# A change to a kernel

A Trainium2 kernel in raw Bass. Each change is traced through the code before it is run; then its result is given, and at the end why.

## The inputs

From the reference program:

~~~python
D_MODEL = 1024
BATCH = 1
SEQ = 2048
DEPTH = 1
D_MIX = D_MODEL
CONV_WIDTH = D_MIX // 2
ATTN_WIDTH = D_MIX - CONV_WIDTH
HEAD_DIM = 64
N_ATTN_HEADS = ATTN_WIDTH // HEAD_DIM
CONV_K = 3
Q_BLOCK = 128
LN_EPS = 1e-5
DEEPNORM_ALPHA = (2.0 * DEPTH) ** 0.25
DEEPNORM_BETA = (8.0 * DEPTH) ** -0.25
PROJ_WIDTH = 4 * CONV_WIDTH + 4 * ATTN_WIDTH
kernel_name = "hymba_shortconv_stickbreaking_deepnorm"
_drawn_inputs = setup_inputs
def setup_inputs(seed: int = 0) -> dict:
    key = jax.random.key(seed)
    k_x, k_in, k_conv, k_out, k_g, k_b = jax.random.split(key, 6)
    x = jax.random.normal(k_x, (BATCH, SEQ, D_MODEL), jnp.float32)
    w_in = jax.random.normal(k_in, (DEPTH, D_MODEL, PROJ_WIDTH), jnp.float32) * (D_MODEL ** -0.5)
    conv_w = jax.random.normal(k_conv, (DEPTH, CONV_K, CONV_WIDTH), jnp.float32) * (CONV_K ** -0.5)
    w_out = jax.random.normal(k_out, (DEPTH, D_MIX, D_MODEL), jnp.float32) * (D_MIX ** -0.5) * DEEPNORM_BETA
    ln_gain = 1.0 + 0.05 * jax.random.normal(k_g, (DEPTH, D_MODEL), jnp.float32)
    ln_bias = 0.02 * jax.random.normal(k_b, (DEPTH, D_MODEL), jnp.float32)
    return {"x": x, "w_in": w_in, "conv_w": conv_w, "w_out": w_out,
            "ln_gain": ln_gain, "ln_bias": ln_bias}
def setup_inputs(seed=0):
    import zlib
    import numpy as np
    out = dict(_drawn_inputs(seed))
    spreads = {}
    factors = {'ln_bias': 2.702}
    for name, (base, spread) in spreads.items():
        noise = np.random.default_rng([zlib.crc32(name.encode()), seed]).standard_normal(out[name].shape)
        drawn = base * np.exp(spread * noise) if base else spread * noise
        out[name] = __import__('jax').numpy.asarray(drawn.astype(out[name].dtype))
    for name, factor in factors.items():
        out[name] = (out[name] * factor).astype(out[name].dtype)
    return out
~~~

## The kernel

This version passes the check below. Parts that the changes do not touch are left out, as marked.

~~~python
import math
import concourse.bass as bass
from concourse import mybir
from contextlib import ExitStack
F32 = mybir.dt.float32
F16 = mybir.dt.float16
ALU = mybir.AluOpType
ACT = mybir.ActivationFunctionType
SEQ, D_MODEL, PROJ = 2048, 1024, 4096
CONV_W = ATTN_W = 512
HEAD_DIM = 64
CONV_K = 3
LN_EPS = 1e-5
ALPHA = 2.0 ** 0.25
PART = 128
DCH = D_MODEL // PART
QT = 512
NQT = SEQ // QT
SUB = QT // PART
NTB = SEQ // PART
PAIRS = ATTN_W // PART
CUT = 60000.0
ROOT = 8.0
X_SCALE, W_SCALE, P_SCALE = 16.0, 512.0, 1024.0
# ... lines 25 to 27 left out
G_B, G_C, G_H, G_ZC, G_Q, G_K, G_V, G_ZA = range(8)
# ... lines 29 to 33 left out
    return out
BLOCKS = blocks_of_pair()
NB = len(BLOCKS)
SUMS_BEFORE = [sum(1 for _, b, _ in BLOCKS[:n] if b > 0) for n in range(NB + 1)]
SUMS = SUMS_BEFORE[NB]
# ... lines 39 to 75 stand in the diff
    mix_lo = nc.dram_tensor("mix_lo", [2 * PAIRS, PART, SEQ], F16, kind="Internal").ap()
    x_rows = x[0].rearrange("(i p) d -> i p d", p=PART)
    out_rows = out[0].rearrange("(i p) d -> i p d", p=PART)
    wo_rows = w_out[0].rearrange("(c p) n -> c p n", p=PART)
    with ExitStack() as ctx:
        def sb(name, shape, dt):
            return ctx.enter_context(nc.sbuf_tensor(name, shape, dt))
        def sem(name):
            return ctx.enter_context(nc.semaphore(name))
        xt_hi = sb("xt_hi", [PART, DCH, SEQ], F16)
        xt_lo = sb("xt_lo", [PART, DCH, SEQ], F16)
        w_raw = sb("w_raw", [PART, 2, DCH, PART], F32)
# ... lines 88 to 103 left out
        u_conv = sb("u_conv", [PART, CONV_K - 1 + SEQ], F32)
# ... lines 105 to 120 left out
        eps = sb("eps", [PART, 1], F32)
        w_scale = sb("w_scale", [PART, 1], F32)
        taps = sb("taps", [PART, PAIRS, CONV_K], F32)
        given = sb("given", [PART, 8], F32)
        stats = sb("stats", [PART, 2, 12], F32)
        mean_var = sb("mean_var", [PART, 2, 2], F32)
        log_var = sb("log_var", [PART, 2], F32)
        rstd = sb("rstd", [PART, 2], F32)
        arg = [ctx.enter_context(nc.psum_tensor(f"arg{i}", [PART, 2, QT], F32)) for i in range(2)]
        sums = ctx.enter_context(nc.psum_tensor("sums", [PART, QT], F32))
        o_acc = ctx.enter_context(nc.psum_tensor("o_acc", [PART, QT], F32))
# ... lines 132 to 145 stand in the diff
        NR = len(rows)
        consts_done = sem("consts_done")
        rows_done = sem("rows_done")
        taps_loaded = sem("taps_loaded")
        x_loaded = [sem(f"x_loaded{i}") for i in range(NX)]
        xh_done, xl_done = sem("xh_done"), sem("xl_done")
        w_loaded = [sem(f"w_loaded{i}") for i in range(2)]
        w_part = sem("w_part")
        w_ready = sem("w_ready")
        unit_done = sem("unit_done")
        proj_free = [sem(f"proj_free{i}") for i in range(2)]
        hi_done = sem("hi_done")
# ... lines 158 to 162 left out
        wt_done, wth_done, wtl_done = sem("wt_done"), sem("wth_done"), sem("wtl_done")
        pv_done = sem("pv_done")
        o_taken, omh_done, oml_done = sem("o_taken"), sem("omh_done"), sem("oml_done")
        om_stored = sem("om_stored")
        gate_in = sem("gate_in")
        u_done = sem("u_done")
        silu_done = sem("silu_done")
        y_step, gates_done, mixed, cmh_done, cml_done = (sem(n) for n in
                                                         ("y_step", "gates_done", "mixed", "cmh_done", "cml_done"))
        cm_stored = sem("cm_stored")
        wo_loaded = [sem(f"wo_loaded{i}") for i in range(2)]
        woh_done, wol_done = sem("woh_done"), sem("wol_done")
# ... lines 175 to 181 stand in the diff
        row_stored = [sem(f"row_stored{i}") for i in range(NR)]
        block = ctx.enter_context(nc.Block())
        ARG_CREDIT, PV_CREDIT, WTL_CREDIT, O_CREDIT, CML_CREDIT = 2, 2, 1, 1, 1
        STORE_CREDIT = 32
        N_CONSTS, N_ROWS = 8 + 3, 9
        units_mid, steps_mid = schedule(False)
        units_last, steps_last = schedule(True)
        def plan(last):
            return (units_last, steps_last) if last else (units_mid, steps_mid)
        def unit_ends(last):
            _, steps = plan(last)
            ends = [[] for _ in range(NB + 1)]
            for n, mine in enumerate(steps):
                ends[n] += [u for u, i in mine if i == PIECES - 1]
            return ends
        def end_of(last, unit):
# ... lines 198 to 205 stand in the diff
        def conv_events(n, last):
            first = end_of(last, LAST_UNIT_ZC) + 1
            gap = 1 if last else 2
            out = []
            for t in range(NQT):
                if min(first + gap * t, NB) == n:
                    out.append(("start", t))
                if min(first + gap * t + 1, NB) == n:
                    out.append(("finish", t))
            return sorted(out, key=lambda e: (e[1], e[0] == "finish"))
# ... lines 216 to 234 stand in the diff
            sp_eng.dma_start(w_raw[:, slot, :, :].rearrange("p c m -> p (c m)"), w_blocks[group, pair])\
                .then_inc(w_loaded[slot], 16)
        @block.sync
        def _(eng):
            load_group(eng, 0, 0, G_Q, 0)
            for k in range(NX):
                eng.dma_start(x_in[k], x_blocks[NTB - 1 - k]).then_inc(x_loaded[k], 16)
                if k == 1:
                    load_group(eng, 1, 1, G_K, 0)
            eng.wait_ge(w_ready, 1)
            load_group(eng, 2, 0, G_V, 0)
            eng.dma_start(taps[:, :, :], conv_taps_in).then_inc(taps_loaded, 16)
            for k in range(NX, NTB):
                if k == NX + 2:
                    eng.wait_ge(w_ready, 2)
                    load_group(eng, 3, 1, G_ZA, 0)
                eng.wait_ge(xh_done, k - NX + 1)
                eng.wait_ge(xl_done, k - NX + 1)
                eng.dma_start(x_in[k % NX], x_blocks[NTB - 1 - k]).then_inc(x_loaded[k % NX], 16)
            eng.wait_ge(w_ready, 3)
            load_group(eng, 4, 0, G_C, 0)
# ... lines 256 to 268 stand in the diff
                            eng.wait_ge(w_ready, p * 8 + (g - 2 + 1))
                            load_group(eng, g, g % 2, GROUPS[j + 1], p + (1 if j + 1 >= 5 else 0))
                    for what, t in conv_events(n, last):
                        if what == "start":
                            continue
                        eng.wait_ge(cml_done, p * NQT + (t + 1 + CML_CREDIT))
# ... lines 275 to 305 stand in the diff
        def _(pe):
            mm = nc.tensor.matmul
# ... lines 308 to 314 stand in the diff
                            for a, b in ((xt_hi, w_hi), (xt_hi, w_lo), (xt_lo, w_hi)):
                                prods.append((slice(s * PART, (s + 1) * PART), a[:, d, tok], b[:, slot, d, :],
                                              d == 0 and a is xt_hi and b is w_hi,
                                              d == DCH - 1 and a is xt_lo))
                else:
                    tok = slice(t * QT, (t + 1) * QT)
# ... lines 321 to 325 left out
                return prods
            def unit_piece(p, index, unit, piece, wait_weights):
                prods = unit_products(unit)
                size = len(prods) // PIECES
                bank = (N_FIRST + index) % 2
# ... lines 331 to 336 stand in the diff
                for cols, lhs, rhs, start, stop in prods[piece * size:(piece + 1) * size]:
                    last = mm(proj[bank][:, cols], lhs, rhs, start=start, stop=stop)
                if piece == PIECES - 1:
                    last.then_inc(unit_done, 1)
            pe.wait_ge(consts_done, N_CONSTS)
            pe.wait_ge(rows_done, N_ROWS)
            for tile in range(NQT):
                if tile < NQT - 1:
                    pe.wait_ge(xl_done, (tile + 1) * SUB)
                    pe.wait_ge(xh_done, (tile + 1) * SUB)
                    for g in range(3):
                        i = 3 * tile + g
                        for piece in range(PIECES):
# ... lines 350 to 361 stand in the diff
                    for bank in range(2):
                        pe.wait_ge(proj_free[bank], p * (N_UNITS // 2) + (units_before + 1 - bank) // 2)
                def scores(n):
                    t, b, c0 = BLOCKS[n]
                    pe.wait_ge(wt_done, p * NB + (n - 2 + 1 + ARG_CREDIT))
# ... lines 367 to 371 left out
                    cols = slice(t * QT + c0, (t + 1) * QT)
# ... lines 373 to 383 left out
                def carried(n):
                    t, b, c0 = BLOCKS[n]
# ... lines 386 to 393 left out
                def sums_within(n):
                    t, b, c0 = BLOCKS[n]
                    pe.wait_ge(spl_done, p * NB + (n + 1))
                    carried(n)
                    first = b == SUB * (t + 1) - 1
# ... lines 399 to 410 left out
                def values(n):
                    t, b, c0 = BLOCKS[n]
                    pe.wait_ge(wtl_done, p * NB + (n + 1 + WTL_CREDIT))
                    first = b == SUB * (t + 1) - 1
# ... lines 415 to 423 left out
                for n in range(NB):
                    half = (len(steps[n]) + 1) // 2
# ... lines 426 to 429 left out
                    pieces(steps[n][half:])
                    if n >= 1:
                        values(n - 1)
                pieces(steps[NB])
                values(NB - 1)
# ... lines 435 to 451 stand in the diff
        def high_place(unit):
            group, t, _ = unit
            tok = slice(t * QT, (t + 1) * QT)
            if group == G_V:
                return (v_hi[:, t * SUB:(t + 1) * SUB, :].rearrange("p s c -> p (s c)"),
                        v_lo[:, t * SUB:(t + 1) * SUB, :].rearrange("p s c -> p (s c)"))
            return (q_hi[:, tok], q_lo[:, tok]) if group == G_Q else (k_hi[:, tok], k_lo[:, tok])
        def first_hi(act, i):
            act.wait_ge(unit_done, i + 1)
            nc.scalar.activation(high_place(UNITS_FIRST[i])[0], proj[i % 2][:, :], ACT.Copy, scale=PROJ_SCALE)\
                .then_inc(hi_done, 1)
        def hi_count(u):
            return u + 1 if u < 3 else 3 + (u - len(UNITS_IN)) + 1
        def take_unit(act, p, u, unit):
# ... lines 466 to 472 stand in the diff
                nc.scalar.activation(high_place(unit)[0], proj[bank][:, :], ACT.Copy, scale=PROJ_SCALE)\
                    .then_inc(hi_done, 1)
                return
# ... lines 476 to 485 stand in the diff
        def _(act):
            act.wait_ge(consts_done, N_CONSTS)
            nc.scalar.preload_act_table_set(TABLES)
            for k in range(NTB):
                act.wait_ge(x_loaded[k % NX], 16 * (k // NX + 1))
                blk = NTB - 1 - k
                nc.scalar.activation(xt_hi[:, :, blk * PART:(blk + 1) * PART],
                                     x_in[k % NX].rearrange("p (c t) -> p c t", t=PART),
# ... lines 494 to 499 stand in the diff
                def softplus_terms(n):
                    c0 = BLOCKS[n][2]
                    e = sp[:, n % 2, :, c0:QT]
                    act.wait_ge(min_done, p * NB + (n + 1))
                    nc.scalar.activation(e, e, ACT.Exp).then_inc(exp1_done, 1)
                    act.wait_ge(exp1_done, p * NB + (n + 1))
                    nc.scalar.activation(e, e, ACT.Ln, bias=1.0).then_inc(ln_done, 1)
                softplus_terms(0)
                for n in range(NB + 1):
                    if n < NB:
                        c0 = BLOCKS[n][2]
                        act.wait_ge(sp_done, p * NB + (n + 1))
# ... lines 512 to 515 left out
                        act.wait_ge(arg_ready, p * NB + (n + 1))
                        act.wait_ge(wtl_done, p * NB + (n + WTL_CREDIT))
                        nc.scalar.activation(wt[:, :, c0:QT], arg[n % 2][:, :, c0:QT], ACT.Exp,
                                             bias=p_bias[:, :], scale=1.0 / ROOT).then_inc(wt_done, 1)
                        act.wait_ge(wt_done, p * NB + (n + 1 + ARG_CREDIT))
                        act.wait_ge(pv_done, p * NB + (n - 2 + 1 + PV_CREDIT))
                        nc.scalar.activation(wt_hi[:, n % 2, :, c0:QT], wt[:, :, c0:QT], ACT.Copy)\
                            .then_inc(wth_done, 1)
                    for u in ends[n]:
                        take_unit(act, p, u, units[u])
# ... lines 526 to 548 stand in the diff
            nc.vector.scalar_tensor_tensor(out=lo, in0=proj[i % 2][:, :], scalar=PROJ_SCALE, in1=hi, op0=ALU.mult,
                                           op1=ALU.subtract).then_inc(proj_free[i % 2], 1)
        @block.vector
        def _(dve):
            stt = nc.vector.scalar_tensor_tensor
# ... lines 554 to 561 left out
            for k in range(NTB):
                dve.wait_ge(xh_done, k + 1)
                blk = NTB - 1 - k
                cols = slice(blk * PART, (blk + 1) * PART)
                stt(out=xt_lo[:, :, cols], in0=x_in[k % NX].rearrange("p (c t) -> p c t", t=PART),
# ... lines 567 to 572 stand in the diff
                def clamp(n):
                    c0 = BLOCKS[n][2]
                    dve.wait_ge(z_ready, p * NB + (n + 1))
                    nc.vector.tensor_scalar(sp[:, n % 2, :, c0:QT], arg[n % 2][:, :, c0:QT], 1.0 / ROOT, EXP_CLAMP,
                                            ALU.mult, ALU.min).then_inc(min_done, 1)
                def softplus_guard(n):
                    c0 = BLOCKS[n][2]
                    dve.wait_ge(ln_done, p * NB + (n + 1))
                    stt(out=sp[:, n % 2, :, c0:QT], in0=arg[n % 2][:, :, c0:QT], scalar=1.0 / ROOT,
                        in1=sp[:, n % 2, :, c0:QT], op0=ALU.mult, op1=ALU.max).then_inc(sp_done, 1)
                def softplus_low(n):
                    c0 = BLOCKS[n][2]
                    dve.wait_ge(sph_done, p * NB + (n + 1))
                    nc.vector.tensor_tensor(sp_lo[:, :, c0:QT], sp[:, n % 2, :, c0:QT], sp_hi[:, :, c0:QT],
                                            ALU.subtract).then_inc(spl_done, 1)
                def split_carry(n):
                    _, b, c0 = BLOCKS[n]
# ... lines 590 to 592 left out
                    nc.vector.tensor_scalar(carry_hi[:, c0:QT], sums[:, c0:QT], CUT, low_rows[:, :],
                                            ALU.min, ALU.mult).then_inc(chi_done, 1)
                    dve.wait_ge(chi_done, p * SUMS + (SUMS_BEFORE[n] + 1))
                    stt(out=carry[:, c0:QT], in0=sums[:, c0:QT], scalar=CUT, in1=carry_hi[:, c0:QT],
                        op0=ALU.min, op1=ALU.subtract).then_inc(carry_done, 1)
                def take(u):
                    group, t, _ = units[u]
# ... lines 600 to 612 stand in the diff
                        stt(out=lo, in0=proj[bank][:, :], scalar=PROJ_SCALE, in1=hi, op0=ALU.mult,
# ... lines 614 to 622 stand in the diff
                                            None, ALU.mult).then_inc(y_step, 1)
                    for j in (1, 0):
                        dve.wait_ge(y_step, p * (3 * NQT) + (3 * t + 2 - j))
                        stt(out=y_conv[:, :], in0=u_conv[:, base + j:base + j + QT], scalar=taps[:, bass.ds(p, 1), j],
                            in1=y_conv[:, :], op0=ALU.mult, op1=ALU.add).then_inc(y_step, 1)
                def conv_high(t):
                    dve.wait_ge(mixed, p * NQT + (t + 1))
                    dve.wait_ge(cm_stored, p * (32 * NQT) + (32 * t + STORE_CREDIT))
                    nc.vector.tensor_copy(cm_hi[:, :], y_conv[:, :]).then_inc(cmh_done, 1)
                def take_output(t):
                    k = NQT - 1 - t
                    n = next(m for m, tt in TILE_END.items() if tt == t)
                    dve.wait_ge(pv_done, p * NB + (n + 1 + PV_CREDIT))
                    if k == 0:
                        dve.wait_ge(silu_done, p * 2 + 1)
                    dve.wait_ge(om_stored, p * (32 * NQT) + (32 * k + STORE_CREDIT))
                    stt(out=o_gated[:, :], in0=o_acc[:, :], scalar=1.0 / P_SCALE,
                        in1=z_attn[:, t * QT:(t + 1) * QT], op0=ALU.mult, op1=ALU.mult).then_inc(o_taken, 1)
                    dve.wait_ge(o_taken, p * NQT + (k + 1 + O_CREDIT))
                    nc.vector.tensor_copy(om_hi[:, :], o_gated[:, :]).then_inc(omh_done, 1)
                clamp(0)
# ... lines 644 to 652 stand in the diff
                    for what, t in conv_events(n, last):
                        (conv_taps if what == "start" else conv_high)(t)
                    if n - 1 in TILE_END:
                        take_output(TILE_END[n - 1])
                    for c in out_weights_at(n, last):
# ... lines 658 to 690 stand in the diff
            credits = [(wt_done, ARG_CREDIT), (pv_done, PV_CREDIT), (wtl_done, WTL_CREDIT), (o_taken, O_CREDIT),
                       (cml_done, CML_CREDIT), (om_stored, STORE_CREDIT), (cm_stored, STORE_CREDIT), (row_summed, 2)]
            for i, (what, n) in enumerate(credits):
# ... lines 694 to 700 stand in the diff
            for dst in (tri, future):
                nc.gpsimd.affine_select(out=dst[:, :], in_=dst[:, :], compare_op=ALU.is_ge, fill=0.0, **below)\
                    .then_inc(consts_done, 1)
            for dst, value in ((root_id, ROOT),):
                nc.gpsimd.affine_select(out=dst[:, :], in_=dst[:, :], compare_op=ALU.not_equal, fill=value, **below)\
                    .then_inc(consts_done, 1)
            def split_weights(slot, raw, loaded, ready_before):
# ... lines 708 to 715 left out
                nc.gpsimd.tensor_tensor(lo, w, hi, ALU.subtract).then_inc(w_ready, 1)
            for g in range(4):
                split_weights(g, g % 2, 16 * (g // 2 + 1), 2 * (g + 1))
            def pair_pool(p, last):
                splits = split_steps(last)
                for n in range(NB + 1):
                    if n < NB:
                        c0 = BLOCKS[n][2]
                        pool.wait_ge(wth_done, p * NB + (n + 1))
                        nc.gpsimd.tensor_tensor(wt_lo[:, n % 2, :, c0:QT], wt[:, :, c0:QT],
# ... lines 726 to 732 stand in the diff
                        tok = slice((NQT - 1 - t) * QT, (NQT - t) * QT)
                        if what == "start":
                            if t == 0:
                                pool.wait_ge(silu_done, p * 2 + 2)
                            nc.gpsimd.tensor_tensor(b_gate[:, tok], b_gate[:, tok], z_conv[:, tok], ALU.mult)\
                                .then_inc(gates_done, 1)
                            pool.wait_ge(gates_done, p * NQT + (t + 1))
                            pool.wait_ge(y_step, p * (3 * NQT) + 3 * (t + 1))
# ... lines 741 to 755 left out
def kernel(**inputs):
# ... lines 757 to 770 left out
    for name, laid in laid_out.items():
        a = _np.ascontiguousarray(laid)
        arrays[f"in_{name}_dram"] = a
        args.append(nc.dram_tensor(f"in_{name}_dram", a.shape, _mybir.dt.from_np(a.dtype), kind="ExternalInput").ap())
    shape, dtype = _OUT
    args.append(nc.dram_tensor("out_0_dram", shape, _mybir.dt.from_np(_np.dtype(dtype)), kind="ExternalOutput").ap())
# ... lines 777 to 779 left out
~~~

## The check

Each version is built for the chip and then run in the instruction-level simulator with its race detector on. The run must end, and the outputs must be finite and agree with the reference within bounds. A version can fail by a data race, a semaphore race, a deadlock, NaN or inf, wrong values, a read of memory that it has not written, or a refusal by the build. The simulator fills memory that was never written with NaN and refuses most reads of bytes that still belong to an earlier tile.

## Change 1, to the kernel above

~~~diff
--- before.py
+++ after.py
@@ -39,37 +39,50 @@
 TILE_END = {n: t for n, (t, b, _) in enumerate(BLOCKS) if b == 0}
 UNITS_IN = [(G_Q, 0, 0), (G_K, 0, 1), (G_V, 0, 2)]
 UNITS_IN += [(G_ZA, t, 3) for t in range(NQT)]
-for _g, _s in ((G_C, 0), (G_H, 1), (G_B, 2), (G_ZC, 3)):
-    UNITS_IN += [(_g, t, _s) for t in range(NQT)]
+UNITS_IN += [(_g, t, _s) for t in reversed(range(NQT)) for _g, _s in ((G_C, 0), (G_H, 1), (G_B, 2), (G_ZC, 3))]
 UNITS_NEXT = [(g, t, s) for t in (3, 2, 1) for g, s in ((G_Q, 0), (G_K, 1), (G_V, 2))]
 UNITS_FIRST = UNITS_NEXT
 N_FIRST, N_UNITS = len(UNITS_FIRST), len(UNITS_IN) + len(UNITS_NEXT)
+G_OUT = 8
+ROWS_EARLY = 2 * SUB
+UNITS_OUT = [(G_OUT, r, h) for r in range(ROWS_EARLY) for h in range(2)]
 PIECES = 6
 STEP_COST, FIRST_COST, TAIL_COST = 350, 500, 250
 LAST_UNIT_ZA, LAST_UNIT_ZC = 6, 22
-def schedule(last):
-    units = UNITS_IN + ([] if last else UNITS_NEXT)
-    pieces = [(u, i) for u in range(len(units)) for i in range(PIECES)]
-    cost = [QT - c0 + STEP_COST for _, _, c0 in BLOCKS] + [TAIL_COST]
-    cost[0] += FIRST_COST
-    total, done, at = sum(cost), 0, 0
-    share = 0.88 if last else 1.0
-    steps = []
-    for n in range(NB + 1):
-        done += cost[n]
-        want = min(len(pieces), round(len(pieces) * done / (total * share)))
-        mine = []
+FIRST_OF_GROUP = {3: 0, 7: 1, 8: 2, 9: 3, 10: 4, 23: 5, 24: 6, 25: 7}
+FREED_BY = {1: 0, 2: 1, 3: 2, 4: 6, 5: 19, 6: 20, 7: 21, 8: 22}
+LAST_UNIT_UPPER = 14
+STEPS_IN_LAST = (0, 15)
+STEPS_OUT_LAST = ((21, 29), (31, 40))
+def step_of_end(tile):
+    return max(m for m, t in TILE_END.items() if t == tile)
+def spread_over(pieces, first, last, steps):
+    cost = [QT - BLOCKS[n][2] + STEP_COST if n < NB else TAIL_COST for n in range(first, last + 1)]
+    if first == 0:
+        cost[0] += FIRST_COST
+    done, at = 0, 0
+    for n in range(first, last + 1):
+        done += cost[n - first]
+        want = round(len(pieces) * done / sum(cost))
         while at < want:
             u, _ = pieces[at]
-            if u >= len(UNITS_IN):
-                tile = units[u][1]
-                end = max(m for m, t in TILE_END.items() if t == tile)
-                if n < end + 2:
+            if len(UNITS_IN) <= u and last == NB and first == 0:
+                if n < step_of_end(UNITS_NEXT[u - len(UNITS_IN)][1]) + 2:
                     break
-            mine.append(pieces[at])
+            steps[n].append(pieces[at])
             at += 1
-        steps.append(mine)
     assert at == len(pieces)
+def schedule(last):
+    units = UNITS_IN + (UNITS_OUT if last else UNITS_NEXT)
+    pieces = [(u, i) for u in range(len(units)) for i in range(PIECES)]
+    steps = [[] for _ in range(NB + 1)]
+    if last:
+        n_in, n_tile = len(UNITS_IN) * PIECES, 2 * SUB * PIECES
+        spread_over(pieces[:n_in], *STEPS_IN_LAST, steps)
+        spread_over(pieces[n_in:n_in + n_tile], *STEPS_OUT_LAST[0], steps)
+        spread_over(pieces[n_in + n_tile:], *STEPS_OUT_LAST[1], steps)
+    else:
+        spread_over(pieces, 0, NB, steps)
     return units, steps
 def layer_program(nc, x, x_blocks, w_blocks, conv_taps_in, w_out, ln_gain, ln_bias, out):
     mix_hi = nc.dram_tensor("mix_hi", [2 * PAIRS, PART, SEQ], F16, kind="Internal").ap()
@@ -132,14 +145,9 @@
         proj = [ctx.enter_context(nc.psum_tensor(f"proj{i}", [PART, QT], F32)) for i in range(2)]
         x_in = [buf[:, h * D_MODEL:(h + 1) * D_MODEL] for buf in (b_gate, z_conv, z_attn) for h in range(2)]
         NX = len(x_in)
-        xth_flat = xt_hi[:, :, :].rearrange("p c t -> p (c t)")
-        xtl_flat = xt_lo[:, :, :].rearrange("p c t -> p (c t)")
-        WO = DCH * D_MODEL
-        wo_hi = xth_flat[:, 0:WO].rearrange("p (c n) -> p c n", c=DCH)
-        wo_lo = xtl_flat[:, 0:WO].rearrange("p (c n) -> p c n", c=DCH)
-        MX = DCH * QT
-        mx_hi = [xth_flat[:, WO + i * MX:WO + (i + 1) * MX].rearrange("p (c t) -> p c t", c=DCH) for i in range(2)]
-        mx_lo = [xtl_flat[:, WO + i * MX:WO + (i + 1) * MX].rearrange("p (c t) -> p c t", c=DCH) for i in range(2)]
+        UPPER = SEQ - D_MODEL
+        wo_hi, wo_lo = xt_hi[:, :, UPPER:SEQ], xt_lo[:, :, UPPER:SEQ]
+        mx_hi, mx_lo = ([xt[:, :, i * QT:(i + 1) * QT] for i in range(2)] for xt in (xt_hi, xt_lo))
         rows = [buf[:, h * D_MODEL:(h + 1) * D_MODEL] for buf in (b_gate, z_conv) for h in range(2)]
         gain = u_conv[:, 0:D_MODEL]
         bias = u_conv[:, D_MODEL:2 * D_MODEL]
@@ -175,7 +183,8 @@
         affine_loaded = sem("affine_loaded")
         mx_loaded = [sem(f"mx_loaded{i}") for i in range(2)]
         row_loaded = [sem(f"row_loaded{i}") for i in range(NR)]
-        row_scaled, sub_ready, row_summed = sem("row_scaled"), sem("sub_ready"), sem("row_summed")
+        mx_later = sem("mx_later")
+        sub_ready, row_summed = sem("sub_ready"), sem("row_summed")
         stats_done, var_done, log_done, rstd_done = (sem(n) for n in
                                                      ("stats_done", "var_done", "log_done", "rstd_done"))
         norm_step, row_done = sem("norm_step"), sem("row_done")
@@ -198,8 +207,7 @@
             return next(n for n, us in enumerate(unit_ends(last)) if unit in us)
         def split_steps(last):
             out = [[] for _ in range(NB + 1)]
-            freed_by = {1: 0, 2: 1, 3: 2, 4: 6, 5: 10, 6: 14, 7: 18, 8: 22}
-            for j, unit in freed_by.items():
+            for j, unit in FREED_BY.items():
                 if not last or j <= 4:
                     out[end_of(last, unit)].append(j)
             return out
@@ -216,19 +224,28 @@
         def out_weights_at(n, last):
             if not last:
                 return []
-            first = end_of(last, len(UNITS_IN) - 1) + 1
-            return [c for c in range(DCH) if min(first + c, NB) == n]
+            first = end_of(last, LAST_UNIT_UPPER) + 1
+            return [c for c in range(DCH) if first + c == n]
+        def rows_at(n, last):
+            return [units_last[u][1] for u in unit_ends(last)[n] if u >= len(UNITS_IN) and units_last[u][2] == 1] \
+                if last and 0 <= n <= NB else []
+        def taken_count(p, u):
+            return p * (N_UNITS // 2) + ((N_FIRST + u) // 2 + 1)
+        IN_UNITS_DONE = N_FIRST + N_UNITS * (PAIRS - 1) + len(UNITS_IN)
         GROUPS = [G_ZA, G_C, G_H, G_B, G_ZC, G_Q, G_K, G_V, G_ZA, G_C]
         def row_of(r):
             return (NQT - 1 - r // SUB) * SUB + r % SUB
         def load_mixed(eng, m):
             t, i = NQT - 1 - m, m % 2
+            eng.wait_ge(unit_done, IN_UNITS_DONE + (0 if m < 2 else 2 * SUB * (m - 1)))
+            if m == 3:
+                eng.wait_ge(mx_later, 32)
             stored = STORE_CREDIT + 32 * (NQT * (PAIRS - 1) + m + 1)
             eng.wait_ge(om_stored, stored)
             eng.wait_ge(cm_stored, stored)
             for src, dst in ((mix_hi, mx_hi[i]), (mix_lo, mx_lo[i])):
                 eng.dma_start(dst, src.rearrange("c p t -> p c t")[:, :, t * QT:(t + 1) * QT])\
-                    .then_inc(mx_loaded[i], 16)
+                    .then_inc(mx_loaded[i] if m < 2 else mx_later, 16)
         def load_row(eng, r, i):
             eng.dma_start(rows[i], x_rows[row_of(r)]).then_inc(row_loaded[i], 16)
         def load_group(sp_eng, g_index, slot, group, pair):
@@ -256,13 +273,6 @@
             def pair_stores(p, last):
                 splits = split_steps(last)
                 for n in range(NB + 1):
-                    for c in [] if n == NB else out_weights_at(n + 1, last):
-                        if c < 2:
-                            eng.wait_ge(w_ready, 3 + 8 * (PAIRS - 1) + 5)
-                        else:
-                            eng.wait_ge(wol_done, c - 1)
-                        eng.dma_start(w_raw[:, c % 2, :, :].rearrange("p c m -> p (c m)"), wo_rows[c])\
-                           .then_inc(wo_loaded[c % 2], 16)
                     for j in splits[n]:
                         if j + 1 <= (4 if last else 9) and j + 1 >= 2:
                             g = 3 + (j + 1)
@@ -275,31 +285,45 @@
                         t = NQT - 1 - t
                         eng.dma_start(mix_hi[p, :, t * QT:(t + 1) * QT], cm_hi[:, :]).then_inc(cm_stored, 16)
                         eng.dma_start(mix_lo[p, :, t * QT:(t + 1) * QT], cm_lo[:, :]).then_inc(cm_stored, 16)
-                    if last and ("finish", NQT - 1) in conv_events(n, last):
-                        eng.wait_ge(cm_stored, STORE_CREDIT + 32 * NQT * PAIRS)
-                        load_mixed(eng, 0)
-                        for i in range(NR):
-                            load_row(eng, i, i)
-                        for name, dst in ((ln_gain, gain), (ln_bias, bias)):
-                            eng.dma_start(dst, name[0:1, :].broadcast_to([PART, D_MODEL])).then_inc(affine_loaded, 16)
-                        load_mixed(eng, 1)
                     if n - 1 in TILE_END:
                         t = TILE_END[n - 1]
                         k = NQT - 1 - t
                         eng.wait_ge(oml_done, p * NQT + (k + 1))
                         eng.dma_start(mix_hi[p + PAIRS, :, t * QT:(t + 1) * QT], om_hi[:, :]).then_inc(om_stored, 16)
                         eng.dma_start(mix_lo[p + PAIRS, :, t * QT:(t + 1) * QT], om_lo[:, :]).then_inc(om_stored, 16)
-            for p in range(PAIRS):
-                pair_stores(p, p == PAIRS - 1)
-            for r in range(NTB):
-                i = r % NR
+                        if last:
+                            load_mixed(eng, k)
+                    for c in out_weights_at(n, last):
+                        if c == 0:
+                            eng.wait_ge(w_ready, 3 + 8 * (PAIRS - 1) + 5)
+                            load_out_weights(eng, 0)
+                            load_out_weights(eng, 1)
+                        if c + 2 < DCH:
+                            eng.wait_ge(wol_done, c + 1)
+                            load_out_weights(eng, c + 2)
+                    if last and ("finish", NQT - 1) in conv_events(n, last):
+                        eng.wait_ge(cm_stored, STORE_CREDIT + 32 * NQT * PAIRS)
+                        for i in range(NR):
+                            load_row(eng, i, i)
+                        for name, dst in ((ln_gain, gain), (ln_bias, bias)):
+                            eng.dma_start(dst, name[0:1, :].broadcast_to([PART, D_MODEL])).then_inc(affine_loaded, 16)
+                    for r in rows_at(n - 1, last):
+                        store_row(eng, r)
+            def load_out_weights(eng, c):
+                eng.dma_start(w_raw[:, c % 2, :, :].rearrange("p c m -> p (c m)"), wo_rows[c])\
+                    .then_inc(wo_loaded[c % 2], 16)
+            def store_row(eng, r):
                 eng.wait_ge(row_done, r + 1)
-                eng.dma_start(out_rows[row_of(r)], rows[i]).then_inc(row_stored[i], 16)
-                if r % SUB == SUB - 1 and r // SUB + 2 < NQT:
-                    load_mixed(eng, r // SUB + 2)
+                eng.dma_start(out_rows[row_of(r)], rows[r % NR]).then_inc(row_stored[r % NR], 16)
                 if r >= 1 and r - 1 + NR < NTB:
                     eng.wait_ge(row_stored[(r - 1) % NR], 16 * ((r - 1) // NR + 1))
                     load_row(eng, r - 1 + NR, (r - 1) % NR)
+            for p in range(PAIRS):
+                pair_stores(p, p == PAIRS - 1)
+            for r in rows_at(NB, True):
+                store_row(eng, r)
+            for r in range(ROWS_EARLY, NTB):
+                store_row(eng, r)
             for i in range(NR):
                 eng.wait_ge(row_stored[i], 16 * (NTB // NR))
         @block.tensor
@@ -308,7 +332,15 @@
             def unit_products(unit):
                 group, t, slot = unit
                 prods = []
-                if group == G_V:
+                if group == G_OUT:
+                    r, half = t, slot
+                    i, tok = r // SUB, slice(r % SUB * PART, (r % SUB + 1) * PART)
+                    for c in range(DCH):
+                        for a, b in ((mx_hi, wo_hi), (mx_hi, wo_lo), (mx_lo, wo_hi)):
+                            prods.append((slice(0, QT), a[i][:, c, tok], b[:, c, half * QT:(half + 1) * QT],
+                                          c == 0 and a is mx_hi and b is wo_hi,
+                                          c == DCH - 1 and a is mx_lo))
+                elif group == G_V:
                     for s in range(SUB):
                         tok = slice(t * QT + s * PART, t * QT + (s + 1) * PART)
                         for d in range(DCH):
@@ -331,6 +363,9 @@
                 if piece == 0:
                     if wait_weights is not None:
                         pe.wait_ge(w_ready, wait_weights)
+                    if unit[0] == G_OUT and unit[2] == 0 and unit[1] % SUB == 0:
+                        pe.wait_ge(wol_done, DCH)
+                        pe.wait_ge(mx_loaded[unit[1] // SUB], 32)
                     uses = (N_FIRST + index) // 2
                     if index >= 0 or uses > 0:
                         pe.wait_ge(proj_free[bank], p * (N_UNITS // 2) + uses)
@@ -350,12 +385,11 @@
                             unit_piece(0, i - N_FIRST, UNITS_FIRST[i], piece, g + 1 if tile == 0 else None)
             pe.wait_ge(xl_done, NTB)
             pe.wait_ge(xh_done, NTB)
-            first_of_group = {3: 0, 7: 1, 11: 2, 15: 3, 19: 4, 23: 5, 24: 6, 25: 7}
             def pair_products(p, last):
                 units, steps = plan(last)
                 def pieces(todo):
                     for u, i in todo:
-                        j = first_of_group.get(u)
+                        j = None if units[u][0] == G_OUT else FIRST_OF_GROUP.get(u)
                         weights = None if j is None else p * 8 + (3 + j + 1)
                         unit_piece(p, u, units[u], i, weights)
                 def taken(p, units_before):
@@ -435,17 +469,14 @@
             with pe.Fori(0, PAIRS - 1) as p:
                 pair_products(p, False)
             pair_products(PAIRS - 1, True)
-            pe.wait_ge(wol_done, DCH)
-            with pe.Fori(0, NQT // 2) as s2:
-                for k in range(2 * SUB):
-                    i, s = k // SUB, k % SUB
-                    if s == 0:
-                        pe.wait_ge(mx_loaded[i], s2 * 32 + 32)
-                    pe.wait_ge(row_summed, s2 * (2 * SUB) + (k - 2 + 1 + 2))
+            with pe.Fori(0, 2) as tile:
+                pe.wait_ge(mx_later, tile * 32 + 32)
+                for s in range(SUB):
+                    pe.wait_ge(row_summed, tile * SUB + (s - 2 + 1 + 2))
                     for half in range(2):
                         for c in range(DCH):
-                            for m, (a, b) in enumerate(((mx_hi[i], wo_hi), (mx_hi[i], wo_lo), (mx_lo[i], wo_hi))):
-                                last = mm(arg[k % 2][:, half, :], a[:, c, s * PART:(s + 1) * PART],
+                            for m, (a, b) in enumerate(((xt_hi, wo_hi), (xt_hi, wo_lo), (xt_lo, wo_hi))):
+                                last = mm(arg[s % 2][:, half, :], a[:, c, bass.ds(tile * QT + s * PART, PART)],
                                           b[:, c, half * QT:(half + 1) * QT],
                                           start=(c == 0 and m == 0), stop=(c == DCH - 1 and m == 2))
                     last.then_inc(sub_ready, 1)
@@ -466,7 +497,7 @@
             group, t, _ = unit
             bank = (N_FIRST + u) % 2
             tok = slice(t * QT, (t + 1) * QT)
-            if group == G_H:
+            if group in (G_H, G_OUT):
                 return
             act.wait_ge(unit_done, p * N_UNITS + (N_FIRST + u + 1))
             if group in (G_Q, G_K, G_V):
@@ -476,10 +507,10 @@
             dst = {G_ZA: z_attn[:, tok], G_B: b_gate[:, tok], G_ZC: z_conv[:, tok],
                    G_C: u_conv[:, CONV_K - 1 + t * QT:CONV_K - 1 + (t + 1) * QT]}[group]
             nc.scalar.activation(dst, proj[bank][:, :], ACT.Copy, scale=PROJ_SCALE).then_inc(proj_free[bank], 1)
-            if t == NQT - 1 and group in (G_ZA, G_ZC):
+            if u in (LAST_UNIT_ZA, LAST_UNIT_ZC):
                 gate = z_attn if group == G_ZA else z_conv
                 for bk, back in ((bank, 0), (1 - bank, 1)):
-                    act.wait_ge(proj_free[bk], p * (N_UNITS // 2) + ((N_FIRST + u - back) // 2 + 1))
+                    act.wait_ge(proj_free[bk], taken_count(p, u - back))
                 nc.scalar.activation(gate[:, :], gate[:, :], ACT.Silu).then_inc(silu_done, 1)
                 nc.scalar.preload_act_table_set(TABLES)
         @block.scalar
@@ -494,6 +525,13 @@
                                      ACT.Copy, scale=X_SCALE).then_inc(xh_done, 1)
                 if k >= SUB and k % SUB < 3:
                     first_hi(act, 3 * (k // SUB - 1) + k % SUB)
+            def deviation(act, i, count):
+                act.wait_ge(var_done, count)
+                nc.scalar.activation(log_var[:, i % 2:i % 2 + 1], mean_var[:, i % 2, 1:2], ACT.Ln,
+                                     bias=eps[:, :]).then_inc(log_done, 1)
+                act.wait_ge(log_done, count)
+                nc.scalar.activation(rstd[:, i % 2:i % 2 + 1], log_var[:, i % 2:i % 2 + 1], ACT.Exp,
+                                     scale=-0.5).then_inc(rstd_done, 1)
             def pair_activations(p, last):
                 units, _ = plan(last)
                 ends = unit_ends(last)
@@ -526,23 +564,19 @@
                     for c in out_weights_at(n, last):
                         act.wait_ge(wo_loaded[c % 2], 16 * (c // 2 + 1))
                         if c == 0:
-                            act.wait_ge(unit_done, N_FIRST + N_UNITS * (PAIRS - 1) + len(units_last))
+                            act.wait_ge(unit_done, N_FIRST + N_UNITS * (PAIRS - 1) + LAST_UNIT_UPPER + 1)
                         nc.scalar.activation(wo_hi[:, c, :], w_raw[:, c % 2, :, :].rearrange("p c m -> p (c m)"),
                                              ACT.Copy, scale=W_SCALE).then_inc(woh_done, 1)
+                    for r in rows_at(n - 1, last):
+                        deviation(act, r % NR, r + 1)
             with act.Fori(0, PAIRS - 1) as p:
                 pair_activations(p, False)
             pair_activations(PAIRS - 1, True)
-            with act.Fori(0, NQT // 2) as s2:
-                for k in range(2 * SUB):
-                    i = k % NR
-                    act.wait_ge(row_loaded[i], s2 * (16 * 2 * SUB // NR) + 16 * (k // NR + 1))
-                    nc.scalar.activation(rows[i], rows[i], ACT.Copy, scale=ALPHA).then_inc(row_scaled, 1)
-                    act.wait_ge(var_done, s2 * (2 * SUB) + (k + 1))
-                    nc.scalar.activation(log_var[:, k % 2:k % 2 + 1], mean_var[:, k % 2, 1:2], ACT.Ln,
-                                         bias=eps[:, :]).then_inc(log_done, 1)
-                    act.wait_ge(log_done, s2 * (2 * SUB) + (k + 1))
-                    nc.scalar.activation(rstd[:, k % 2:k % 2 + 1], log_var[:, k % 2:k % 2 + 1], ACT.Exp,
-                                         scale=-0.5).then_inc(rstd_done, 1)
+            for r in rows_at(NB, True):
+                deviation(act, r % NR, r + 1)
+            with act.Fori(0, 2) as tile:
+                for s in range(SUB):
+                    deviation(act, s, tile * SUB + (ROWS_EARLY + s + 1))
         def first_low(dve, i):
             dve.wait_ge(hi_done, i + 1)
             hi, lo = high_place(UNITS_FIRST[i])
@@ -567,6 +601,24 @@
                     scalar=X_SCALE, in1=xt_hi[:, :, cols], op0=ALU.mult, op1=ALU.subtract).then_inc(xl_done, 1)
                 if k >= SUB and k % SUB < 3:
                     first_low(dve, 3 * (k // SUB - 1) + k % SUB)
+            def row_statistics(i, count):
+                for half in range(2):
+                    nc.vector.bn_stats(stats[:, i % 2, 6 * half:6 * half + 6], rows[i][:, half * QT:(half + 1) * QT])\
+                        .then_inc(stats_done, 1)
+                dve.wait_ge(stats_done, count(2))
+                nc.vector.memset(given[:, 0:1], 0.0)
+                nc.vector.bn_aggr(mean_var[:, i % 2, :], stats[:, i % 2, :]).then_inc(var_done, 1)
+            def normalise(i, before):
+                if i == 0:
+                    dve.wait_ge(affine_loaded, 32)
+                dve.wait_ge(var_done, before(1) + 1)
+                dve.wait_ge(rstd_done, before(1) + 1)
+                nc.vector.tensor_scalar(rows[i], rows[i], mean_var[:, i % 2, 0:1], rstd[:, i % 2:i % 2 + 1],
+                                        ALU.subtract, ALU.mult).then_inc(norm_step, 1)
+                dve.wait_ge(norm_step, before(2) + 1)
+                nc.vector.tensor_tensor(rows[i], rows[i], gain, ALU.mult).then_inc(norm_step, 1)
+                dve.wait_ge(norm_step, before(2) + 2)
+                nc.vector.tensor_tensor(rows[i], rows[i], bias, ALU.add).then_inc(row_done, 1)
             def pair_vectors(p, last):
                 units, _ = plan(last)
                 ends = unit_ends(last)
@@ -600,13 +652,22 @@
                     bank = (N_FIRST + u) % 2
                     if group == G_H:
                         dve.wait_ge(unit_done, p * N_UNITS + (N_FIRST + u + 1))
-                        if t == 0:
-                            for bk in range(2):
-                                last_c = max(v for v in range(u) if (N_FIRST + v) % 2 == bk)
-                                dve.wait_ge(proj_free[bk], p * (N_UNITS // 2) + ((N_FIRST + last_c) // 2 + 1))
+                        dve.wait_ge(proj_free[1 - bank], taken_count(p, u - 1))
                         at = u_conv[:, CONV_K - 1 + t * QT:CONV_K - 1 + (t + 1) * QT]
                         stt(out=at, in0=proj[bank][:, :], scalar=PROJ_SCALE, in1=at, op0=ALU.mult, op1=ALU.mult)\
                             .then_inc(proj_free[bank], 1)
+                    elif group == G_OUT:
+                        r, half = units[u][1:]
+                        cols = slice(half * QT, (half + 1) * QT)
+                        dve.wait_ge(unit_done, p * N_UNITS + (N_FIRST + u + 1))
+                        if half == 0:
+                            dve.wait_ge(row_loaded[r % NR], 16 * (r // NR + 1))
+                        stt(out=rows[r % NR][:, cols], in0=rows[r % NR][:, cols], scalar=ALPHA * W_SCALE,
+                            in1=proj[bank][:, :], op0=ALU.mult, op1=ALU.add).then_inc(proj_free[bank], 1)
+                        if half == 1:
+                            dve.wait_ge(proj_free[1 - bank], taken_count(p, u - 1))
+                            dve.wait_ge(proj_free[bank], taken_count(p, u))
+                            row_statistics(r % NR, lambda per: per * (r + 1))
                     elif group in (G_Q, G_K, G_V):
                         dve.wait_ge(hi_done, p * 12 + (9 + hi_count(u)))
                         hi, lo = high_place(units[u])
@@ -614,9 +675,8 @@
                             op1=ALU.subtract).then_inc(proj_free[bank], 1)
                 def conv_taps(t):
                     if t == 0:
-                        for bk in range(2):
-                            last_h = max(v for v in range(15) if (N_FIRST + v) % 2 == bk)
-                            dve.wait_ge(proj_free[bk], p * (N_UNITS // 2) + ((N_FIRST + last_h) // 2 + 1))
+                        last_h = max(v for v, unit in enumerate(UNITS_IN) if unit[0] == G_H)
+                        dve.wait_ge(proj_free[(N_FIRST + last_h) % 2], taken_count(p, last_h))
                     dve.wait_ge(cml_done, p * NQT + (t + CML_CREDIT))
                     base = (NQT - 1 - t) * QT
                     nc.vector.tensor_scalar(y_conv[:, :], u_conv[:, base + 2:base + 2 + QT], taps[:, bass.ds(p, 1), 2],
@@ -644,9 +704,9 @@
                 for n in range(NB + 1):
                     if n < NB:
                         softplus_guard(n)
-                        softplus_low(n)
                         if n + 1 < NB:
                             clamp(n + 1)
+                        softplus_low(n)
                         split_carry(n)
                     for u in ends[n]:
                         take(u)
@@ -658,33 +718,23 @@
                         dve.wait_ge(woh_done, c + 1)
                         stt(out=wo_lo[:, c, :], in0=w_raw[:, c % 2, :, :].rearrange("p c m -> p (c m)"),
                             scalar=W_SCALE, in1=wo_hi[:, c, :], op0=ALU.mult, op1=ALU.subtract).then_inc(wol_done, 1)
+                    for r in rows_at(n - 1, last):
+                        normalise(r % NR, lambda per, r=r: per * r)
             with dve.Fori(0, PAIRS - 1) as p:
                 pair_vectors(p, False)
             pair_vectors(PAIRS - 1, True)
-            dve.wait_ge(affine_loaded, 32)
-            with dve.Fori(0, NQT // 2) as s2:
-                for k in range(2 * SUB):
-                    i = k % NR
-                    this = s2 * (2 * SUB) + (k + 1)
-                    dve.wait_ge(sub_ready, this)
-                    dve.wait_ge(row_scaled, this)
-                    stt(out=rows[i], in0=arg[k % 2][:, :, :].rearrange("p h n -> p (h n)"),
-                        scalar=1.0 / W_SCALE, in1=rows[i], op0=ALU.mult, op1=ALU.add).then_inc(row_summed, 1)
-                    dve.wait_ge(row_summed, s2 * (2 * SUB) + (k + 1 + 2))
-                    for half in range(2):
-                        nc.vector.bn_stats(stats[:, k % 2, 6 * half:6 * half + 6], rows[i][:, half * QT:(half + 1) * QT])\
-                            .then_inc(stats_done, 1)
-                    dve.wait_ge(stats_done, s2 * (4 * SUB) + 2 * (k + 1))
-                    nc.vector.memset(given[:, 0:1], 0.0)
-                    nc.vector.bn_aggr(mean_var[:, k % 2, :], stats[:, k % 2, :]).then_inc(var_done, 1)
-                    dve.wait_ge(var_done, this)
-                    dve.wait_ge(rstd_done, this)
-                    nc.vector.tensor_scalar(rows[i], rows[i], mean_var[:, k % 2, 0:1], rstd[:, k % 2:k % 2 + 1],
-                                            ALU.subtract, ALU.mult).then_inc(norm_step, 1)
-                    dve.wait_ge(norm_step, s2 * (4 * SUB) + (2 * k + 1))
-                    nc.vector.tensor_tensor(rows[i], rows[i], gain, ALU.mult).then_inc(norm_step, 1)
-                    dve.wait_ge(norm_step, s2 * (4 * SUB) + (2 * k + 2))
-                    nc.vector.tensor_tensor(rows[i], rows[i], bias, ALU.add).then_inc(row_done, 1)
+            for r in rows_at(NB, True):
+                normalise(r % NR, lambda per, r=r: per * r)
+            with dve.Fori(0, 2) as tile:
+                for s in range(SUB):
+                    dve.wait_ge(sub_ready, tile * SUB + (s + 1))
+                    dve.wait_ge(row_loaded[s], tile * 16 + 16 * (ROWS_EARLY // NR + 1))
+                    stt(out=rows[s], in0=rows[s], scalar=ALPHA * W_SCALE,
+                        in1=arg[s % 2][:, :, :].rearrange("p h n -> p (h n)"), op0=ALU.mult, op1=ALU.add)\
+                        .then_inc(row_summed, 1)
+                    dve.wait_ge(row_summed, tile * SUB + (s + 1 + 2))
+                    row_statistics(s, lambda per: tile * (SUB * per) + per * (ROWS_EARLY + s + 1))
+                    normalise(s, lambda per: tile * (SUB * per) + per * (ROWS_EARLY + s))
         @block.gpsimd
         def _(pool):
             below = dict(pattern=[[-1, PART]], base=0, channel_multiplier=1)
@@ -694,7 +744,7 @@
                 nc.gpsimd.memset(given[:, i:i + 1], 0.0).then_inc(what, n)
             fills = [(tri[:, :], -ROOT), (future[:, :], -CUT), (root_id[:, :], 0.0),
                      (ones[:, :], 1.0), (p_bias[:, :], math.log(P_SCALE)),
-                     (eps[:, :], LN_EPS), (w_scale[:, :], W_SCALE), (u_conv[:, 0:CONV_K - 1], 0.0)]
+                     (eps[:, :], LN_EPS * W_SCALE * W_SCALE), (w_scale[:, :], W_SCALE), (u_conv[:, 0:CONV_K - 1], 0.0)]
             for dst, value in fills:
                 nc.gpsimd.memset(dst, value).then_inc(consts_done, 1)
             pool.wait_ge(consts_done, len(fills))
@@ -726,7 +776,7 @@
                                                 wt_hi[:, n % 2, :, c0:QT], ALU.subtract).then_inc(wtl_done, 1)
                     for j in splits[n]:
                         g = 3 + j
-                        unit = {1: 0, 2: 1, 3: 2, 4: 6, 5: 10, 6: 14, 7: 18, 8: 22}[j]
+                        unit = FREED_BY[j]
                         pool.wait_ge(unit_done, p * N_UNITS + (N_FIRST + unit + 1))
                         split_weights(g % 4, g % 2, p * 64 + 16 * (g // 2 + 1), p * 16 + 2 * (g + 1))
                     for what, t in conv_events(n, last):
~~~

### Trace

1. The hunks in order.
- Unit order becomes C, H, B, ZC per tile, for t=3,2,1,0. `UNITS_OUT` adds 16 output units, and the schedule gets fixed step windows.
- `wo_hi/lo` move to columns 1024..2047 of `xt_hi/xt_lo`, and `mx_hi/lo` to 0..1023.
- `mx_later` is new and `row_scaled` is gone.
- `FREED_BY` replaces the two freeing tables. `out_weights_at` starts after unit 14.
- `load_mixed` gains a `unit_done` wait and the `mx_later` route.
- Sync: `load_mixed` moves to the tile ends, while weight loads, row loads and row stores move inside the steps.
- PE: `G_OUT` products in `proj`, then a two-tile tail into `arg`.
- ACT: `G_OUT` skipped, Silu keyed by unit number, `deviation` split out.
- DVE: H waits change, `G_OUT` rows are summed in `rows`, statistics and normalisation are split, and `clamp(n + 1)` precedes `softplus_low(n)`.
- Pool: `eps` is scaled by W_SCALE squared, and the table name changes.

2. Unit numbers. Q, K, V are 0..2 and ZA 3..6. C is 7,11,15,19; H is 8,12,16,20; B is 9,13,17,21; ZC is 10,14,18,22. `FIRST_OF_GROUP` gives 7,8,9,10 to j=1..4, hence g=4..7 and slots 0,1,2,3. These match the slots in `UNITS_IN`. Is a slot overwritten early? j=5 refills slot 0 after unit 19, the last C; j=6, 7 and 8 follow 20, 21 and 22. `FREED_BY` closes this.

3. Buffer overlay. Units 7..14 are the tiles t=3 and t=2, the last readers of columns 1024..2047 in the last pair. ACT waits for `LAST_UNIT_UPPER + 1` before writing `wo_hi`. DVE writes `wo_lo` after `woh_done`. The mixed loads write columns 0..1023 after `IN_UNITS_DONE` = 9 + 96 + 23 = 128 units. For m=2 the wait is 136, which covers rows 0..3, the readers of slot 0. For m=3 it is 144, which covers rows 4..7. The overlay is safe.

4. Bank counts. Unit 23 of the last pair uses bank (9+23)%2 = 0 and waits `proj_free[0]` for 48+16 = 64. Before it 128 units have run, 64 per bank. For H unit 8 (bank 1), DVE waits `proj_free[0]` for `taken_count(p, 7)` = 16p+9, which is the C unit of the same tile. That orders ACT's write to `u_conv` before the H multiply. Unit 22 (bank 1) and unit 21 (bank 0) gate the Silu in the same way. No fault here.

5. The blocks. `blocks_of_pair` is left out. The printed lines fix its shape: a tile starts at `b == SUB * (t + 1) - 1` and ends at `b == 0`, one `o_acc` serves one tile at a time, and `k = NQT - 1 - t` makes t=3 first. Tiles hold 16, 12, 8 and 4 blocks, so `TILE_END` is {15: 3, 27: 2, 35: 1, 39: 0} and NB is 40. The window ending at 40 agrees with `steps[NB]`.

6. The last pair's input units. 23*6 = 138 pieces go over steps 0..15. Step 15 costs at most 512+350 = 862. With diagonal c0 of 384, 256, 128, 0 the sum is 16*862 - 768 + 500 = 13524. After step 14, `want` is round(138*12662/13524) = 129. Unit 22 holds pieces 132..137, so it ends in step 15. A different arrangement of c0 would not move nine pieces out of that step.

7. The conv events. `first = end_of(last, LAST_UNIT_ZC) + 1` = 16 and the gap is 1. Starts are at 16,17,18,19 and finishes at 17,18,19,20. So `conv_events(16, True)` holds only ("start", 0), and ("finish", 0) is in `conv_events(17, True)`.

8. Sync at n=16 of the last pair. The conv loop meets only "start" and takes `continue`, so no `cm_stored` store is issued. Then `n - 1 in TILE_END` holds with t=3, k=0. Sync waits `oml_done`, issues the two attention stores, and runs `load_mixed(eng, 0)`. The wait on `unit_done` 128 can be met, since those units finish in step 15.

9. Can the next waits be met? `stored = STORE_CREDIT + 32 * (NQT * (PAIRS - 1) + m + 1)` = 32 + 32*13 = 448. For `om_stored`, twelve earlier tile stores give 384, the credit gives 32, and the two just issued give 32: total 448, met. For `cm_stored`, the credit 32 plus twelve conv tiles of pairs 0..2 at 32 each gives 416. The missing 32 come from `eng.dma_start(mix_hi[p, ...], cm_hi...)` and its low partner for conv event 0 of the last pair.

10. Who issues those two DMAs? The printed increments of `cm_stored` are the initial credit and the two stores in `pair_stores`, on this same sync engine, at n=17. They stand behind the `eng.wait_ge(cm_stored, 448)` of n=16 in one instruction stream. The Trainium skill's page on DMA says that a semaphore wait happens on the issuing sequencer before dispatch, so the later DMAs are never issued. Is there an earlier path for them? The removed code called `load_mixed(eng, 0)` only at ("finish", NQT-1), after a wait for every `cm_stored`. The new call has no such position. The wait at 448 stays at 416 for ever.

11. Effect on the others. With sync stopped, conv event 1 on DVE waits for `cm_stored` 448 before `conv_high`, and DVE stops there. PE also lacks `mx_loaded[0]`. No engine can release sync. This holds on every schedule.

12. Remaining places. The row sum uses ALPHA*512 times x plus a product scaled by 512, and `eps` is scaled by 512 squared, so the normalised result is unchanged. Its operands are one SBUF and one PSUM input on DVE, which is legal. `deviation` and `normalise` count r+1, which matches `var_done`. The tail sums wait for `row_loaded[s]` at 48 and then 64, the third and fourth loads of each buffer. `clamp(n + 1)` writes the other half of `sp` than the one `softplus_low(n)` reads. Whether PE issues `scores(n + 1)` before `sums_within(n)`, which waits for `spl_done`, is in left-out lines; if it did not, the result would also be a hang, and the verdict does not rest on it.

13. Weighing. Slots, overlay, bank counts and scaling close. The certain fault is the self-wait of sync at n=16 of the last pair: it needs `cm_stored` 448 while its own stores of n=17 would supply the last 32. Nothing met earlier in the printed lines fails. The forecast is a deadlock.

Verdict before the run: it deadlocks (chance of passing: 4 in 100).

### Result

The version deadlocked.

~~~text
DeadlockException: Deadlock detected!
simulate(): machine quiescent with 21 timeline(s) still parked — deadlock:
  core 0 I-242: parked on SemWait { wait: SyncWait { sync_type: semaphore, id: 146, ant_name: Some("cm_stored"), wait_mode: sem_ge_imm, wait_value: Some(448), wait_reg: None }, receive_overhead_ns: 0 }
  core 0 I-4347: parked on SemWait { wait: SyncWait { sync_type: semaphore, id: 125, ant_name: Some("spl_done"), wait_mode: sem_ge_imm, wait_value: Some(140), wait_reg: None }, receive_overhead_ns: 12 }
  core 0 I-6812: parked on SemWait { wait: SyncWait { sync_type: semaphore, id: 148, ant_name: Some("wo_loaded1"), wait_mode: sem_ge_imm, wait_value: Some(64), wait_reg: None }, receive_overhead_ns: 8 }
  core 0 I-8180: parked on SemWait { wait: SyncWait { sync_type: semaphore, id: 146, ant_name: Some("cm_stored"), wait_mode: sem_ge_imm, wait_value: Some(448), wait_reg: None }, receive_overhead_ns: 7 }
[cut]
~~~

## Trying a fix

Step 10 found this fault. I-242 is sync's wait on `cm_stored` for 448 in `load_mixed(eng, 0)` at n=16. The lines parked on 448, `spl_done` 140 and `wo_loaded1` 64 follow. The repair must issue tile 0's conv stores before that load.

~~~diff
--- before.py
+++ after.py
@@ -292,5 +292,5 @@
                         eng.dma_start(mix_hi[p + PAIRS, :, t * QT:(t + 1) * QT], om_hi[:, :]).then_inc(om_stored, 16)
                         eng.dma_start(mix_lo[p + PAIRS, :, t * QT:(t + 1) * QT], om_lo[:, :]).then_inc(om_stored, 16)
-                        if last:
+                        if last and k > 0:
                             load_mixed(eng, k)
                     for c in out_weights_at(n, last):
@@ -304,4 +304,5 @@
                     if last and ("finish", NQT - 1) in conv_events(n, last):
                         eng.wait_ge(cm_stored, STORE_CREDIT + 32 * NQT * PAIRS)
+                        load_mixed(eng, 0)
                         for i in range(NR):
                             load_row(eng, i, i)
~~~

At n=20 all conv stores are issued and `cm_stored` is 544, while `om_stored` has been able to reach 448 since n=16, so tile 0 loads before its first output unit at step 21. Tiles 1 to 3 load at n=28, 36 and 40, behind their conv stores. The counts of rows, `unit_done` and `mx_later` close. The main risk is a race or wrong value in the output steps, which the deadlock kept from running. Chance of passing: 80 in 100.

The patched version passed the check.

The run confirms that `load_mixed(eng, 0)` behind the conv stores frees sync and that the later steps hold; the patched version was not run on a chip. The patch cures the fault. Tile 0 now loads at n=20 behind `cm_stored` 544, though 448 would do, so the overlap from n=17 is given up. The place after the ("finish", 0) stores would keep it.

## Why change 1 failed

The deciding rule comes from the code's stream order and the Trainium skill's DMA page: a wait holds the issuing sequencer before dispatch, so an engine cannot wait for DMAs that stand later in its own stream. Before the change, the call stood at ("finish", NQT - 1), behind every conv store, and that position kept its waits satisfiable. A chip would hang too (not run).

The trace in hindsight. Steps 8 to 10 decided it and hold. Step 11 foresaw the DVE wait. The list in step 1 is loose: the output-weight loads and the first row loads were already inside the steps of `pair_stores`, and the change only moves them there. The step numbers in 6 rested on block offsets in left-out lines; the parked waits agree with them, since a DVE stopped in `conv_high(1)` at n=18 leaves `spl_done` one short of 140. The doubt in step 12 about `scores(n + 1)` and `spl_done` is settled: the patched version leaves `clamp(n + 1)` before `softplus_low(n)` and passes.

To carry over. When a semaphore wait is moved earlier in an engine's stream, compute the awaited count at the new place and check that none of the missing increments depend, directly or through another engine, on instructions that the same engine issues later.
